# A change to a kernel

A Trainium2 kernel in raw Bass. Each change is traced through the code before it is run; then its result is given, and at the end why.

## The inputs

From the reference program:

~~~python
D_MODEL = 1024
BATCH = 1
SEQ = 512
DEPTH = 2
N_META = 16
Q_BLOCK = 128
GROUP_HEAD_DIM = 64
D_MIX = D_MODEL
ATTN_HEADS = 8
ATTN_HEAD_DIM = 64
D_ATTN = ATTN_HEADS * ATTN_HEAD_DIM
D_CONV = D_MIX // 4
D_SC = D_MIX - D_ATTN - D_CONV
CONV_KERNEL = 31
SC_KERNEL = 3
D_FF = 2816
FFN_KERNEL = 3
RMS_EPS = 1e-6
LN_EPS = 1e-5
IN_SPLITS = (D_ATTN, D_ATTN, D_ATTN, ATTN_HEADS,
             D_CONV, D_CONV,
             D_SC, D_SC, D_SC)
D_IN = sum(IN_SPLITS)
NEG_INF = -1e30
HEAD_DIM = 64
N_HEADS = D_MODEL // HEAD_DIM
N_MIXERS = 4
GROUP_HEADS = N_HEADS // N_MIXERS
GROUP_WIDTH = GROUP_HEADS * HEAD_DIM
D_FF_2 = 4 * D_MODEL
NORM_EPS = 1e-6
NEG_INF_2 = -1e30
FORCE = 1e30
TINY = 1e-30
N_BUCKETS = 32
MAX_DISTANCE = 128
N_BIAS_HEADS = 3 * GROUP_HEADS
MOBA_BLOCK = 256
MOBA_TOPK = 3
MOBA_Q_CHUNK = 64
NSA_KV_DIM = HEAD_DIM
CMP_LEN = 32
CMP_STRIDE = 16
CMP_HIDDEN = 256
SLC_LEN = 64
SLC_TOPN = 4
WINDOW = 512
DIFF_HALF = HEAD_DIM // 2
D_IN_2 = sum(SPLIT_SIZES)
def setup_inputs(seed=0):
    out = dict(first_inputs(seed))
    for name, value in second_inputs(seed + 1).items():
        if name != "x":
            out[name + "_2"] = value
    return out
def setup_inputs(seed=0):
    import zlib
    import numpy as np
    out = dict(_drawn_inputs(seed))
    spreads = {}
    factors = {'a_ln_b': 3.727,
     'norm_attn_2': 2.803,
     'cmp_pos_k_2': 8.0,
     'cmp_pos_v_2': 6.96,
     'cmp_k_w1_2': 3.24,
     'cmp_k_w2_2': 3.237,
     'diff_lambda_2': 8.0,
     'diff_subln_2': 4.67}
    for name, (base, spread) in spreads.items():
        noise = np.random.default_rng([zlib.crc32(name.encode()), seed]).standard_normal(out[name].shape)
        drawn = base * np.exp(spread * noise) if base else spread * noise
        out[name] = jnp.asarray(drawn.astype(out[name].dtype))
    for name, factor in factors.items():
        out[name] = (out[name] * factor).astype(out[name].dtype)
    return out
~~~

## The kernel

This version passes the check below. Parts that the changes do not touch are left out, as marked.

~~~python
from contextlib import ExitStack, nullcontext
import numpy as np
import concourse.bass as bass
from concourse import mybir
F32 = mybir.dt.float32
F32R = mybir.dt.float32r
ALU = mybir.AluOpType
ACT = mybir.ActivationFunctionType
AX_X = mybir.AxisListType.X
P = 128
D = 1024
KD = D // P
DEPTH = 2
# ... lines 14 to 16 left out
NEG = 1e30
DH = 64
# ... lines 19 to 25 left out
TB = SEQ
HEADS_B = 4
FF2 = 4096
N_CMP = 31
CMP_LEN, CMP_STRIDE, CMP_HID = 32, 16, 256
N_BUCKETS = 32
N_SLC, SLC_LEN, SLC_TOP = 8, 64, 4
# ... lines 33 to 35 left out
SLOT = 16 * UNIT
class Signal:
    def __init__(self, sem, per_layer, step=1):
        self.sem, self.per_layer, self.step = sem, per_layer, step
    def at(self, layer, n):
        return layer * (self.per_layer * self.step) + n * self.step
def pass_waits(eng, S):
    eng.sem_inc(S["passed"], 1)
# ... lines 44 to 53 left out
        self.nc, self.ctx = nc, ctx
    def sb(self, name, shape, dtype=F32):
        return self.ctx.enter_context(self.nc.sbuf_tensor(name, shape, dtype))
# ... lines 57 to 60 left out
    count, src = source
# ... lines 62 to 91 left out
    for c, (b_hi, _) in enumerate(b):
        mm = nc.tensor.matmul(out[c], a_lo, b_hi, start=False, stop=stop)
# ... lines 94 to 103 left out
def norm_stage(nc, S, layer, use, T, x, gain, out, residual=None, plain=False):
    ps, sq, rstd = S["psum"], S["scratch"], S["rstd"]
# ... lines 106 to 109 left out
        def _(act):
            for k in range(KD):
                nc.scalar.activation(sq[:, k, 0:T], x[:, k, 0:T], ACT.Square).then_inc(S["squared"].sem, 1)
            act.wait_ge(S["summed"].sem, S["summed"].at(layer, use + 1))
            nc.scalar.activation(split(rstd[:, 0:T], T), banks(ps, 0, T), ACT.Ln,
                                 bias=S["eps6"][:, 0:1]).then_inc(S["rooted"].sem, 1)
            act.wait_ge(S["rooted"].sem, S["rooted"].at(layer, use + 1))
            nc.scalar.activation(rstd[:, 0:T], rstd[:, 0:T], ACT.Exp, scale=-0.5).then_inc(S["rstd_ready"].sem, 1)
            if in_parts:
                for k in range(KD):
                    act.wait_ge(S["scaled"].sem, S["scaled"].at(layer, KD * use + k + 1))
                    nc.scalar.activation(out[0][:, k, 0:T], sq[:, k, 0:T], ACT.Copy).then_inc(S["rounded"].sem, 1)
        @block.tensor
        def _(pe):
            for k in range(KD):
                pe.wait_ge(S["squared"].sem, S["squared"].at(layer, KD * use + k + 1))
                for c, (c0, cn) in enumerate(chunks(T)):
                    last = nc.tensor.matmul(ps[:, c, 0:cn], S["mean_mat"][:, :], sq[:, k, c0:c0 + cn],
                                            start=(k == 0), stop=(k == KD - 1))
            last.then_inc(S["summed"].sem, 1)
        @block.vector
        def _(dve):
            dve.wait_ge(S["rstd_ready"].sem, S["rstd_ready"].at(layer, use + 1))
            for k in range(KD + 2):
                if k < KD:
                    nc.vector.scalar_tensor_tensor(out=value[:, k, 0:T], in0=x[:, k, 0:T], scalar=gain[:, k:k + 1],
                                                   in1=rstd[:, 0:T], op0=ALU.mult,
                                                   op1=ALU.mult).then_inc(S["scaled"].sem, 1)
                if k >= 2 and residual is not None:
                    dve.wait_ge(S["scaled"].sem, S["scaled"].at(layer, KD * use + k - 1))
                    nc.vector.tensor_tensor(residual[:, k - 2, 0:T], residual[:, k - 2, 0:T], out[:, k - 2, 0:T], ALU.add)
                elif k >= 2 and in_parts:
                    dve.wait_ge(S["rounded"].sem, S["rounded"].at(layer, KD * S["split_norm"][use] + k - 1))
                    nc.vector.tensor_tensor(out[1][:, k - 2, 0:T], sq[:, k - 2, 0:T],
                                            out[0][:, k - 2, 0:T].bitcast(F32), ALU.subtract)
def linear_stage(nc, S, W, layer, T, weights, slots, x, base, mm_base, part_base, free_base, then,
                 units=KD, tile_parts=1, evacuate="copy", out=None, out_parts=None):
    ps, mm_done, free, w_lo = S["psum"], W["mm_done"], S["psum_free"], W["w_lo"]
# ... lines 148 to 156 left out
        def _(sp):
            ring_feed(sp, W, layer, base, w_lo, lambda j: j * per_slot + (part_base + per_slot),
                      (slots, weights), then)
        @block.tensor
        def _(pe):
            with pe.Fori(0, rounds) as it:
                for j in range(4):
                    b, first, last = j // tile_parts, j % tile_parts == 0, (j + 1) % tile_parts == 0
                    if first:
                        pe.wait_ge(free.sem, free.at(layer, it * bufs + (free_base + b + 1)))
                    pe.wait_ge(w_lo.sem, w_lo.at(layer, it * 4 + (part_base + j + 1)))
                    for k in range(units):
                        kx, cols = (j % tile_parts) * units + k, slice(k * UNIT, (k + 1) * UNIT)
                        mm = product(nc, [ps[:, wide * b + c, 0:cn] for c, (_, cn) in enumerate(chunks(T))],
                                     (W["hi"][:, j % 2, cols], W["lo"][:, j % 2, cols]),
                                     [(x_hi[:, kx, c0:c0 + cn], x_lo[:, kx, c0:c0 + cn]) for c0, cn in chunks(T)],
                                     first and k == 0, last and k == units - 1)
                    mm.then_inc(mm_done.sem, 1)
# ... lines 175 to 237 left out
def fox_stage(nc, S, layer, M):
    ps, ident = S["psum"], S["ident"]
# ... lines 240 to 248 left out
        M[x] for x in ("meta_q", "meta_n", "meta_top", "meta_sum", "meta_p", "meta_pt"))
    scored, maxed, joined, split_top, turned, rows_out = (
        S[x] for x in ("fx_scored", "fx_maxed", "fx_joined", "fx_split_top", "fx_turned", "fx_rows_out"))
    score_t, probs, mixed, copied, logged, inverted, scaled = (
        S[x] for x in ("fx_score_t", "fx_probs", "fx_mixed", "fx_copied", "fx_logged", "fx_inverted", "fx_scaled"))
# ... lines 254 to 269 left out
    with nc.Block() as block:
        @block.tensor
        def _(pe):
            def score(pair, u):
# ... lines 274 to 286 left out
                for h in range(2):
                    rows = slice(DH * h, DH * (h + 1))
# ... lines 289 to 295 left out
            def transposed(pair, jj):
# ... lines 297 to 314 left out
                for h in range(2):
                    rows = slice(DH * h, DH * (h + 1))
# ... lines 317 to 375 left out
        def _(act):
# ... lines 377 to 386 left out
            def log_sums(pair):
# ... lines 388 to 390 left out
                for h in range(2):
                    rows, other = slice(DH * h, DH * (h + 1)), slice(DH * (1 - h), DH * (2 - h))
# ... lines 393 to 416 left out
        def _(dve):
# ... lines 418 to 450 left out
            def copy_mixed(pair):
                dve.wait_ge(mixed.sem, mixed.at(layer, K * (pair + 1)))
                for h in range(2):
                    rows = slice(DH * h, DH * (h + 1))
# ... lines 455 to 460 left out
            for pair in range(PAIRS):
# ... lines 462 to 466 left out
                else:
# ... lines 468 to 480 left out
                    for h in range(2):
                        rows = slice(DH * h, DH * (h + 1))
# ... lines 483 to 486 left out
        def _(pool):
# ... lines 488 to 491 left out
            pass_waits(pool, S)
            for part, w in enumerate((qk_hi, qk_lo)):
                for h in range(2):
                    rows = slice(DH * h, DH * (h + 1))
# ... lines 496 to 499 left out
            pass_waits(pool, S)
            for pair in range(PAIRS):
                pool.wait_ge(copied.sem, copied.at(layer, pair + 1))
# ... lines 503 to 519 left out
def in_stage_a(nc, S, W, layer, A, M):
    ps, mm_done, w_lo = S["psum"], W["mm_done"], W["w_lo"]
# ... lines 522 to 541 left out
    with nc.Block() as block:
        @block.sync
        def _(sp):
            full = W["full"]
            for j in range(12):
                sp.wait_ge(w_lo.sem, w_lo.at(layer, 2 * j + 2 if j < 5 else QK + 2 * (j - 5)))
                src = A["win"][layer, j + 2] if j < 10 else A["wout"][layer, j - 10]
                sp.dma_start(W["tiles"][:, j % 2, :], src).then_inc(full[j % 2], 16)
        @block.tensor
        def _(pe):
# ... lines 552 to 568 left out
            pass_waits(pe, S)
# ... lines 570 to 611 left out
        def _(act):
# ... lines 613 to 656 left out
            for half in range(2):
                nc.scalar.activation(f_rows[64 * half:64 * half + HEADS_A, :], fx[:, :], ACT.Copy).then_inc(f_step.sem, 1)
# ... lines 659 to 771 left out
def head_norm_stage(nc, S, layer, M):
    ps, y, sq = S["psum"], M["y"], S["scratch"]
# ... lines 774 to 776 left out
        S[x] for x in ("hn_sq", "hn_pe", "hn_ln", "hn_root", "hn_dve", "hn_high"))
    with nc.Block() as block:
        @block.tensor
        def _(pe):
            for k in range(KD):
                pe.wait_ge(hn_sq.sem, hn_sq.at(layer, k + 1))
                if k >= 4:
                    pe.wait_ge(hn_ln.sem, hn_ln.at(layer, k - 3))
                for c, (c0, cn) in enumerate(chunks(TA)):
                    mm = nc.tensor.matmul(ps[:, 2 * (k % 4) + c, 0:cn], S["mean64"][:, :], sq[:, k, c0:c0 + cn],
                                          start=True, stop=True)
                mm.then_inc(hn_pe.sem, 1)
        @block.scalar
        def _(act):
            for k in range(KD):
                nc.scalar.activation(sq[:, k, :], y[:, k, :], ACT.Square).then_inc(hn_sq.sem, 1)
            for k in range(KD):
                act.wait_ge(hn_pe.sem, hn_pe.at(layer, k + 1))
                nc.scalar.activation(split(sq[:, k, :], TA), banks(ps, 2 * (k % 4), TA), ACT.Ln,
                                     bias=S["eps6"][:, 0:1]).then_inc(hn_ln.sem, 1)
            for k in range(KD + 2):
                if k < KD:
                    act.wait_ge(hn_ln.sem, hn_ln.at(layer, k + 1))
                    nc.scalar.activation(sq[:, k, :], sq[:, k, :], ACT.Exp, scale=-0.5).then_inc(hn_root.sem, 1)
                if k >= 2:
                    act.wait_ge(hn_dve.sem, hn_dve.at(layer, k - 1))
                    nc.scalar.activation(u_hi[:, k - 2, :], y[:, k - 2, :], ACT.Copy).then_inc(hn_high.sem, 1)
        @block.vector
        def _(dve):
            for k in range(KD + 2):
                if k < KD:
                    dve.wait_ge(hn_root.sem, hn_root.at(layer, k + 1))
                    nc.vector.scalar_tensor_tensor(out=y[:, k, :], in0=y[:, k, :], scalar=g[:, k:k + 1],
                                                   in1=sq[:, k, :], op0=ALU.mult,
                                                   op1=ALU.mult).then_inc(hn_dve.sem, 1)
                if k >= 2:
                    dve.wait_ge(hn_high.sem, hn_high.at(layer, k - 1))
                    nc.vector.tensor_tensor(u_lo[:, k - 2, :], y[:, k - 2, :], u_hi[:, k - 2, :].bitcast(F32),
                                            ALU.subtract)
def up_stage_a(nc, S, W, layer, A, M, hid):
    ps, mm_done, w_lo = S["psum"], W["mm_done"], W["w_lo"]
    u_hi, u_lo = M["u"]
    free, convolved, activated, gated = S["psum_free"], S["ff_conv"], S["ff_act"], S["ff_gated"]
    multiplied, high_out = S["ff_mult"], S["ff_high"]
# ... lines 821 to 824 left out
    with nc.Block() as block:
        @block.sync
        def _(sp):
            ring_feed(sp, W, layer, base, w_lo, lambda j: j * 2 + (part_base + 2),
                      (FF_PAIRS, lambda j: A["wup"][layer, j]), lambda j: A["wdown"][layer, j])
        @block.tensor
        def _(pe):
            with pe.Fori(0, rounds) as it:
                for j in range(4):
                    pe.wait_ge(free.sem, free.at(layer, it * 4 + (free_base + j + 1)))
                    pe.wait_ge(w_lo.sem, w_lo.at(layer, it * 4 + (part_base + j + 1)))
                    for k in range(KD):
                        cols = slice(k * UNIT, (k + 1) * UNIT)
                        mm = product(nc, [ps[:, 2 * j + c, 0:cn] for c, (_, cn) in enumerate(chunks(TA))],
                                     (W["hi"][:, j % 2, cols], W["lo"][:, j % 2, cols]),
                                     [(u_hi[:, k, c0:c0 + cn], u_lo[:, k, c0:c0 + cn]) for c0, cn in chunks(TA)],
                                     k == 0, k == KD - 1)
                    mm.then_inc(mm_done.sem, 1)
        @block.scalar
        def _(act):
# ... lines 845 to 847 left out
            def step(it, last):
                for j in range(4):
# ... lines 850 to 853 left out
                    nc.scalar.activation(split(z_pad[:, j, TAPS_SHORT - 1:TAPS_SHORT - 1 + TA], TA),
                                         banks(ps, 2 * j, TA), ACT.Copy).then_inc(free.sem, 1)
                    if j % 2 == 1:
                        act.wait_ge(convolved.sem, convolved.at(layer, it * 4 + (4 + j)))
                        nc.scalar.activation(cv[:, j - 1, :], cv[:, j - 1, :], ACT.Silu).then_inc(activated.sem, 1)
                        act.wait_ge(multiplied.sem, multiplied.at(layer, it * 2 + (j // 2 + 1)))
                        nc.scalar.activation(hid[0][:, it * 2 + j // 2, :], cv[:, j, :], ACT.Copy).then_inc(high_out.sem, 1)
# ... lines 861 to 866 left out
        def _(dve):
            def low(it, j):
                weight_low(nc, dve, W, layer, j % 2, (j // 2) % 2, (j % 2) * LOT, LOT, it * 4 + (part_base + j + 1))
            def step(it, last):
                for j in range(4):
# ... lines 872 to 885 left out
                    if j % 2 == 1:
                        dve.wait_ge(activated.sem, activated.at(layer, m + 1))
                        dve.wait_ge(convolved.sem, convolved.at(layer, it * 4 + (4 + j + 1)))
                        nc.vector.tensor_tensor(cv[:, j, :], cv[:, j - 1, :], cv[:, j, :],
                                                ALU.mult).then_inc(multiplied.sem, 1)
# ... lines 891 to 897 left out
def first_stack(nc, G, A, h):
    with ExitStack() as ctx:
        sb = Scope(nc, ctx).sb
        def sem(name):
            return ctx.enter_context(nc.semaphore(name))
        def signal(name, per_layer, step=1):
            return Signal(sem(name), per_layer, step)
# ... lines 905 to 914 left out
        M = {"col": col, "steps": STEPS_A, "strip": strip, "strip_meta": strip_meta, "fixed": fixed}
        ring = {"tiles": G["ring"], "full": [sem(f"slot{s}_full_a") for s in range(2)],
                "mm_done": signal("mm_done_a", MM_A), "per_layer": SLOTS_A,
                "w_hi": signal("w_hi_a", LOTS_A), "w_lo": signal("w_lo_a", LOTS_A)}
        S = dict(G["consts"])
        S.update(
            psum=G["psum"], rstd=rstd, ones=ones, split_norm={0: 0, 2: 1},
# ... lines 922 to 934 left out
        for name in ("hn_sq", "hn_pe", "hn_ln", "hn_root", "hn_dve", "hn_high"):
            S[name] = signal(name, KD)
        for name, per in (("scored", 20), ("maxed", 20), ("joined", 4), ("split_top", 8), ("turned", 4), ("rows_out", 4),
                          ("score_t", 20), ("probs", 20), ("mixed", 20), ("copied", 4), ("logged", 8), ("inverted", 4),
                          ("scaled", 4)):
            S["fx_" + name] = signal("fx_" + name, per)
        consts_in, masks_in = sem("consts_in_a"), sem("masks_in_a")
        with nc.Block() as block:
            @block.sync
            def _(sp):
                sp.dma_start(G["ring"][:, 0, 0:8 * P], A["fixed_a"]).then_inc(consts_in, 16)
# ... lines 946 to 951 stand in the diff
            @block.scalar
            def _(act):
                act.wait_ge(consts_in, 16)
                nc.scalar.activation(fixed[:, :], G["ring"][:, 0, 0:8 * P], ACT.Copy)
        def weight_parts(scope, name, units=KD):
            hi, lo = scope.parts(name, 2, units * UNIT)
            return {**ring, "hi": hi, "lo": lo}
        def mixer(layer, scope):
# ... lines 960 to 972 left out
            with nc.Block() as block:
                @block.sync
                def _(sp):
                    sp.dma_start(cols[:, :], A["cols_a"][layer]).then_inc(S["cols_in"].sem, 16)
                    first_slots(sp, ring, lambda j: A["win"][layer, j])
                    sp.wait_ge(S["cols_in"].sem, S["cols_in"].at(layer, 1))
                    pass_waits(sp, S)
                @block.tensor
                def _(pe):
                    pe.sem_inc(ring["mm_done"].sem, 2)
                @block.vector
                def _(dve):
                    nc.vector.memset(M["a_pad"][:, :, 0:TAPS_LONG - 1], 0.0)
                    nc.vector.memset(M["p_pad"][:, :, 0:TAPS_SHORT - 1], 0.0)
                @block.gpsimd
                def _(pool):
                    ones = M["v"][:, :, :, DH:2 * DH].rearrange("p j n d -> p (j n) d")
                    nc.gpsimd.memset(ones, 1.0)
                    nc.gpsimd.memset(M["f_rows"][:, :].bitcast(F32), 0.0)
                    for w in M["qk"]:
                        nc.gpsimd.memset(w[:, 8 * TA:8 * TA + P].bitcast(F32), 0.0)
            with ExitStack() as inner:
                local = Scope(nc, inner)
# ... lines 996 to 999 left out
                    def _(pool):
                        for w in M["u_wide"]:
                            nc.gpsimd.memset(w[:, KD * TA:KD * TA + P].bitcast(F32), 0.0)
# ... lines 1003 to 1005 left out
            with ExitStack() as inner:
                local = Scope(nc, inner)
# ... lines 1008 to 1014 left out
            with ExitStack() as inner:
                local = Scope(nc, inner)
# ... lines 1017 to 1021 left out
        def glu(layer, scope):
            with ExitStack() as up_scope:
                hid = scope.parts("hid_a", FF_PAIRS, TA)
                local = Scope(nc, up_scope)
                M["u"] = local.parts("u_up_a", KD, TA)
                with ExitStack() as inner:
                    S["scratch"] = Scope(nc, inner).sb("squares_up_a", [P, KD, TA])
                    norm_stage(nc, S, layer, 2, TA, h, col("ffn_pre"), M["u"])
# ... lines 1030 to 1035 stand in the diff
                up_stage_a(nc, S, weight_parts(local, "w_up_a"), layer, A, M, hid)
            y = scope.sb("y_down_a", [P, KD, TA])
            with ExitStack() as inner:
                linear_stage(nc, S, weight_parts(Scope(nc, inner), "w_down_a", 11), layer, TA,
# ... lines 1040 to 1043 left out
        with nc.Fori(0, DEPTH) as layer:
# ... lines 1045 to 1053 left out
NEAR = 2 * P
ROW_LEN = 3 * P
FAR_LEN = 1024
# ... lines 1057 to 1063 left out
CMP_PAD = 32
# ... lines 1065 to 1073 left out
N_FIXED_B = 14 * P
# ... lines 1075 to 1080 left out
    + [{"q": F_NSQ + n, "k": "slc", "v": V_SLC, "strip": 4 + 2 * n, "y": Y_NS + n, "gate": 2 + n, "onto": True,
        "selected": True} for n in range(2)])
STEPS_B, HALF_ROW = 4, 48
# ... lines 1084 to 1103 stand in the diff
                sp.dma_start(h[:, :, :], A["x"]).then_inc(loaded, 16)
# ... lines 1105 to 1138 stand in the diff
                                          rows_of[:, c * ROW_LEN:(c + 1) * ROW_LEN], start=True, stop=True)
                mm.then_inc(multiplied, 1)
                for c in range(2):
# ... lines 1142 to 1160 stand in the diff
        @block.scalar
# ... lines 1162 to 1168 stand in the diff
                act.dma_start(M["strips"][:, hd, :].rearrange("p (a c) -> p a c", a=2), src).then_inc(consts_in, 16)
def project_stage_b(nc, S, W, layer, A, M):
    ps, mm_done, w_lo = S["psum"], W["mm_done"], W["w_lo"]
    u_hi, u_lo = M["u"]
    fm_hi, fm_lo, plain, v = *M["fm"], M["plain"], M["v"]
# ... lines 1174 to 1179 left out
    with nc.Block() as block:
        @block.sync
        def _(sp):
            for js in range(2, 14):
                sp.wait_ge(w_lo.sem, w_lo.at(layer, 2 * (js - 1)))
                src = A["win_b"][layer, js] if js < 8 else A["wv_b"][layer, js - 8] if js < 12 else A["wcmp"][layer, js - 12]
                sp.dma_start(W["tiles"][:, js % 2, :], src).then_inc(W["full"][js % 2], 16)
# ... lines 1187 to 1192 stand in the diff
                        pe.wait_ge(low_out.sem, low_out.at(layer, L_SPLIT.index(p - 4) + 1))
                    else:
                        pe.wait_ge(high_out.sem, high_out.at(layer, p - 3))
# ... lines 1196 to 1219 left out
        def _(act):
            def high(p):
                act.wait_ge(W["full"][p // 2 % 2], slot_full(W, layer, p // 4 * 2, 0))
                act.wait_ge(mm_done.sem, mm_done.at(layer, used(p - 2) if p >= 2 else MM0))
                nc.scalar.activation(W["hi"][:, p % 2, :], W["tiles"][:, p // 2 % 2, p % 2 * n:(p % 2 + 1) * n],
                                     ACT.Copy).then_inc(W["w_hi"].sem, 1)
            def heads(dst, i, n_pairs, src):
                at = v[:, i, dst:dst + 192 * n_pairs].rearrange("p (n g d) -> p n g d", n=n_pairs, g=3)[:, :, 0:3:2, :]
                return nc.scalar.activation(at, src, ACT.Copy)
            high(0)
# ... lines 1230 to 1236 stand in the diff
                out = plain[:, p, :] if p < 4 else plain[:, 4, :] if p == L_CMP else fm_hi[:, L_SPLIT.index(p), :]
                scale = DH ** -0.5 if p in L_QUERY else (DH // 2) ** -0.5 if p in L_HALF_QUERY else 1.0
                nc.scalar.activation(out, ps[:, p % 4, :], ACT.Copy, scale=scale).then_inc(high_out.sem, 1)
# ... lines 1240 to 1257 left out
        def _(dve):
# ... lines 1259 to 1262 left out
            for p in range(LOTS - 2):
                low(p + 2)
                if p in L_SPLIT:
                    at = L_SPLIT.index(p)
                    dve.wait_ge(high_out.sem, high_out.at(layer, p + 1))
                    scale = DH ** -0.5 if p in L_QUERY else (DH // 2) ** -0.5 if p in L_HALF_QUERY else 1.0
                    nc.vector.scalar_tensor_tensor(out=fm_lo[:, at, :], in0=ps[:, p % 4, :], scalar=scale,
                                                   in1=fm_hi[:, at, :].bitcast(F32), op0=ALU.mult,
# ... lines 1271 to 1276 stand in the diff
                    nc.gpsimd.memset(groups[:, :, n_, 1, :], 1.0)
EXP_BOUND, GELU_BOUND = 40.0, 25.0
STICK_UNITS = [(it, st) for it in range(2) for st in (3, 2, 1, 0)]
def stick_stage(nc, S, ring, layer, A, M):
    ps, w, mm_done, plain, v, col, y = S["psum"], ring["tiles"], ring["mm_done"], M["plain"], M["v"], M["col"], M["y"]
# ... lines 1282 to 1286 left out
    xb, hg, hgv = M["xb"], M["hg"], M["hgv"]
# ... lines 1288 to 1295 left out
    with nc.Block() as block:
        @block.sync
        def _(sp):
            ring_feed(sp, ring, layer, base, mm_done, lambda j: j + (mm_base + 1),
                      (4, lambda j: A["wcmp"][layer, j]), lambda j: A["wout_b"][layer, j])
        @block.tensor
        def _(pe):
            def compress(kv, s):
                if s == 0:
                    pe.wait_ge(blocks_in.sem, blocks_in.at(layer, kv + 1))
                pe.wait_ge(ring["full"][s], slot_full(ring, layer, base, kv))
# ... lines 1307 to 1314 left out
            def z_term(g):
                it, st = STICK_UNITS[g]
                if g >= 3:
                    pe.wait_ge(weight.sem, weight.at(layer, g - 2))
                    pass_waits(pe, S)
                for hh in range(2):
                    rows = slice(DH * hh, DH * (hh + 1))
# ... lines 1322 to 1324 left out
            def logits(g):
# ... lines 1326 to 1328 left out
                pass_waits(pe, S)
# ... lines 1330 to 1332 left out
                        nc.tensor.matmul(out[:, P * (jt - st):n], M["neg_ones"][:, :], term(jt)[:, hh, :],
                                         start=False, stop=False, skip_group_check=True)
                    nc.tensor.matmul(out[:, 0:P], ident_r, mask_r, start=False, stop=False, skip_group_check=True)
                    mm = nc.tensor.matmul(out, M["tri"][:, :], term(st)[:, hh, :], start=False, stop=True,
                                          skip_group_check=True)
                mm.then_inc(logit.sem, 1)
            def mix(g):
# ... lines 1340 to 1343 left out
                pass_waits(pe, S)
                for hh in range(2):
                    rows = slice(DH * hh, DH * (hh + 1))
# ... lines 1347 to 1407 left out
        def _(dve):
# ... lines 1409 to 1431 left out
                nc.vector.tensor_tensor(diag, diag, M["mask01"][:, :].unsqueeze(1).to_broadcast([P, 2, P]),
                                        ALU.mult).then_inc(softplus.sem, 1)
            bound_of(0)
            bound_of(1)
            for kv in range(2):
                rows = slice(64 * kv, 64 * kv + 64)
# ... lines 1438 to 1454 left out
            nc.vector.memset(hgv[:, :, :], 0.0).then_inc(cleared.sem, 1)
            nc.vector.memset(M["v_cmp"][:, :, :], 0.0).then_inc(cleared.sem, 1)
# ... lines 1457 to 1494 left out
            for h in range(HEADS_B):
                rows = slice(CMP_PAD * h, CMP_PAD * (h + 1))
                nc.vector.tensor_copy(M["v_cmp"][rows, h // 2, DH * (h % 2):DH * (h % 2 + 1)], ps[rows, 7, 192:192 + DH])
            dve.wait_ge(mixed.sem, mixed.at(layer, U))
            nc.vector.tensor_copy(y[:, Y_SB + 1, :], ps[:, 6, :])
def attend_stage_b(nc, S, layer, M):
    ps, ident, fix = S["psum"], S["ident"], M["fix"]
    fm, crossed, v, y, strips = M["fm"], M["crossed"], M["v"], M["y"], M["strips"]
    prob, junk, top, top_turned, top_rows, sums, part_y, gate = (
        M[x] for x in ("prob", "junk", "top", "top_turned", "top_rows", "sums", "part_y", "gate"))
    cn, cmax, csum, pc, k_cmp, v_cmp = (M[x] for x in ("cn", "cmax", "csum", "pc", "k_cmp", "v_cmp"))
    imp, gt, eq, rank = (M[x] for x in ("imp", "gt", "eq", "rank"))
    scored, maxed, joined, split_top, turned, rows_out = (
        S["at_" + x] for x in ("scored", "maxed", "joined", "split_top", "turned", "rows_out"))
    score_t, biased, probs, mixed, copied, logged, inverted, pooled = (
# ... lines 1510 to 1515 left out
    def rows(u, h):
        at = DH * h + 32 * u.get("half", 0)
# ... lines 1518 to 1532 left out
    with nc.Block() as block:
        @block.tensor
        def _(pe):
            def score(n, step):
# ... lines 1537 to 1541 left out
                if step == 0 and n:
                    pe.wait_ge(rows_out.sem, rows_out.at(layer, n))
                    side_read(n - 1)
                pass_waits(pe, S)
# ... lines 1546 to 1558 left out
            def turn_top(n):
# ... lines 1560 to 1564 left out
                mm.then_inc(turned.sem, 1)
            def side(n):
                if n == 0:
                    pe.wait_ge(side_dve.sem, side_dve.at(layer, D_C0 + 8))
                    pass_waits(pe, S)
# ... lines 1570 to 1576 left out
                        mm = nc.tensor.matmul(ps[:, 1, N_SLC * i:N_SLC * (i + 1)], pc[:, P * i:P * (i + 1)], M["cover"][:, :],
                                              start=True, stop=True)
# ... lines 1579 to 1593 left out
            def transposed(n, step):
# ... lines 1595 to 1601 left out
                if step == 0:
                    pe.wait_ge(rows_out.sem, rows_out.at(layer, n + 1))
                pass_waits(pe, S)
# ... lines 1605 to 1615 left out
            def mix(n, step):
# ... lines 1617 to 1619 left out
                if step == 0 and n:
                    pe.wait_ge(copied.sem, copied.at(layer, n))
                    pe.wait_ge(logged.sem, logged.at(layer, 2 * n))
                pass_waits(pe, S)
# ... lines 1624 to 1645 left out
            for n in range(6):
                if n >= 2:
                    pe.wait_ge(gate_out.sem, gate_out.at(layer, n - 1))
                pass_waits(pe, S)
# ... lines 1650 to 1666 left out
        def _(act):
# ... lines 1668 to 1699 left out
            nc.scalar.activation(M["gate_rows"][0:12, :], ps[0:12, 4, :], ACT.Copy).then_inc(side_act.sem, 1)
            act.wait_ge(side_dve.sem, side_dve.at(layer, D_C0 + 3))
            nc.scalar.activation(cn[:, :], cn[:, :], ACT.Exp).then_inc(side_act.sem, 1)
            for n in range(6):
                act.wait_ge(gate_pe.sem, gate_pe.at(layer, n + 1))
                nc.scalar.activation(gate[:, n, :], ps[:, 4 + n % 2, :], ACT.Copy).then_inc(gate_out.sem, 1)
            act.wait_ge(side_pe.sem, side_pe.at(layer, C_TURNED))
            nc.scalar.activation(pc[:, :], ps[:, 1, :], ACT.Copy).then_inc(side_act.sem, 1)
# ... lines 1708 to 1719 left out
        def _(dve):
# ... lines 1721 to 1725 left out
            def maxima(n, step):
                u, i = UNITS_B[n], K - 1 - step
                w = P * (i + 1)
                near, far = min(w, NEAR), w - min(w, NEAR)
# ... lines 1730 to 1734 left out
                pass_waits(dve, S)
# ... lines 1736 to 1746 left out
            def split_maxima(n):
                dve.wait_ge(maxed.sem, maxed.at(layer, K * (n + 1)))
                dve.wait_ge(joined.sem, joined.at(layer, n + 1))
                if n:
                    dve.wait_ge(turned.sem, turned.at(layer, n))
# ... lines 1752 to 1764 left out
            def rows_of_maxima(n):
                dve.wait_ge(turned.sem, turned.at(layer, n + 1))
                nc.vector.tensor_copy(top_rows[:, :], ps[:, 0, :]).then_inc(rows_out.sem, 1)
# ... lines 1768 to 1775 left out
            def copy_mixed(n):
# ... lines 1777 to 1787 left out
                last.then_inc(copied.sem, 1)
# ... lines 1789 to 1808 left out
                    then(nc.vector.tensor_tensor(by_i, by_i, M["valid"][:, :].unsqueeze(2).to_broadcast([P, 4, HEADS_B]), ALU.mult))
# ... lines 1810 to 1816 left out
                then(nc.vector.tensor_tensor(flat, ps[:, 1, 0:4 * N_SLC], M["imp_scale"][:, :], ALU.mult))
            def select():
# ... lines 1819 to 1822 left out
                then(nc.vector.tensor_tensor(flat, flat, M["imp_add"][:, :], ALU.add))
                nc.vector.tensor_tensor(gt[:, :, :, :], other, own, ALU.is_gt)
                then(nc.vector.tensor_tensor(eq[:, :, :, :], other, own, ALU.is_equal))
                tri8 = M["tri8"][:, :].rearrange("p (j k) -> p j k", j=N_SLC).unsqueeze(1).to_broadcast(wide)
# ... lines 1827 to 1864 left out
        def _(pool):
# ... lines 1866 to 1870 left out
            for n, u in enumerate(UNITS_B):
                out = part_y[:, :] if u.get("onto") else y[:, u["y"], :]
                pool.wait_ge(copied.sem, copied.at(layer, n + 1))
# ... lines 1874 to 1887 left out
def split_y_stage(nc, S, layer, y, parts):
    y_high = S["y_high"]
    with nc.Block() as block:
        @block.scalar
        def _(act):
            for k in range(KD):
                nc.scalar.activation(parts[0][:, k, :], y[:, k, :], ACT.Copy).then_inc(y_high.sem, 1)
        @block.vector
        def _(dve):
            for k in range(KD):
                dve.wait_ge(y_high.sem, y_high.at(layer, k + 1))
                nc.vector.tensor_tensor(parts[1][:, k, :], y[:, k, :], parts[0][:, k, :].bitcast(F32), ALU.subtract)
def second_stack(nc, G, A, h_all, out):
    h = h_all[:, :, META:TA]
    with ExitStack() as ctx:
        sb = Scope(nc, ctx).sb
        def sem(name):
            return ctx.enter_context(nc.semaphore(name))
        def signal(name, per_layer, step=1):
            return Signal(sem(name), per_layer, step)
        cols = sb("cols_b", [P, N_COLS_B])
        strips = sb("strips", [P, 3 * HEADS_B, 2 * NEAR])
        fixed = sb("fixed_b", [P, N_FIXED_B], F32R)
# ... lines 1911 to 1913 left out
        def col(name):
            return cols[:, COLS_B[name][0]:COLS_B[name][1]]
        M = {"col": col, "strips": strips, "fixed": fixed, "ring": G["ring"],
# ... lines 1917 to 1923 stand in the diff
                            ("cover", [P, N_SLC]), ("imp_scale", [P, 4 * N_SLC]),
# ... lines 1925 to 1932 stand in the diff
        S = dict(G["consts"])
        S.update(
            psum=G["psum"], rstd=sb("rstd_b", [P, TB]), split_norm={0: 0, 1: 1}, rounded=signal("rounded_b", 2 * KD),
# ... lines 1936 to 1942 stand in the diff
            lam_step=signal("lam_step", 5), gelu=signal("gelu", 7), cmp_placed=signal("cmp_placed", 1),
            crossed=signal("crossed", 1), sb_cleared=signal("sb_cleared", 2),
            sb_z=signal("sb_z", 8), sb_bounded=signal("sb_bounded", 8), sb_ln=signal("sb_ln", 16), sb_softplus=signal("sb_softplus", 16),
            sb_logit=signal("sb_logit", 8), sb_weight=signal("sb_weight", 8), sb_mixed=signal("sb_mixed", 8),
            sb_stored=signal("sb_stored", 1), y_high=signal("y_high_b", KD),
            side_pe=signal("side_pe", 8), side_act=signal("side_act", 9), side_dve=signal("side_dve", 21),
            gate_pe=signal("gate_pe", 6), gate_out=signal("gate_out", 6), at_cleared=signal("at_cleared", 2))
        U = len(UNITS_B)
        for name, per in (("scored", U * STEPS_B), ("maxed", U * STEPS_B), ("joined", U), ("split_top", 2 * U), ("turned", U),
                          ("rows_out", U), ("score_t", U * STEPS_B), ("biased", U * STEPS_B), ("probs", U * STEPS_B),
                          ("mixed", U * STEPS_B), ("copied", U), ("logged", 2 * U), ("inverted", U),
                          ("pooled", pool_steps(U))):
            S["at_" + name] = signal("at_" + name, per)
        load_constants_b(nc, A, M)
        def weight_parts(scope, name):
            hi, lo = scope.parts(name, 2, KD * UNIT)
            return {**ring, "hi": hi, "lo": lo}
        def mixer(layer, scope):
# ... lines 1961 to 1972 stand in the diff
                def _(pe):
                    pe.sem_inc(ring["mm_done"].sem, 2)
            with ExitStack() as inner:
                local = Scope(nc, inner)
                M["u"] = local.parts("u_in_b", KD, TB)
                W = weight_parts(local, "w_in_b")
# ... lines 1979 to 1982 left out
            with ExitStack() as inner:
                local = Scope(nc, inner)
# ... lines 1985 to 2000 left out
            with ExitStack() as inner:
                local = Scope(nc, inner)
# ... lines 2003 to 2027 left out
            def _(sp):
                sp.dma_start(cols[:, 0:KD], A["final_g"]).then_inc(final_in, 16)
                sp.wait_ge(final_in, 16)
# ... lines 2031 to 2035 left out
            def _(sp):
                sp.dma_start(out, result[:, :, :]).then_inc(out_done, 16)
                sp.wait_ge(out_done, 16)
def constants_b():
# ... lines 2040 to 2046 left out
    fwd = np.zeros((N_BUCKETS + 1, 1024), np.float32)
# ... lines 2048 to 2057 left out
    turn = np.zeros((P, P))
    for head in range(HEADS_B):
        for block in range(N_CMP):
# ... lines 2061 to 2066 left out
    cover = np.zeros((HEADS_B, CMP_PAD, N_SLC))
# ... lines 2068 to 2073 left out
    out["tri8"] = np.tile((np.arange(8)[None, :] < np.arange(8)[:, None]).reshape(1, -1), (P, 1))
    valid = np.ones((P, 4))
# ... lines 2076 to 2094 left out
    at = np.cumsum([0] + sizes)
# ... lines 2096 to 2185 left out
def build(nc, A, out):
    with ExitStack() as ctx:
        def sb(name, shape):
            return ctx.enter_context(nc.sbuf_tensor(name, shape, F32))
        h = sb("h", [P, KD, TA])
        ring = sb("ring", [P, 2, SLOT])
        psum = ctx.enter_context(nc.psum_tensor("psum", [P, 8, 512], F32))
# ... lines 2193 to 2202 stand in the diff
        second_stack(nc, G, A, h, out)
def kernel(**inputs):
    import concourse.bacc as bacc
# ... lines 2206 to 2210 left out
    A = {k[3:]: nc.dram_tensor(k, v.shape, mybir.dt.from_np(v.dtype), kind="ExternalInput").ap()
# ... lines 2212 to 2217 left out
~~~

## The check

Each version is built for the chip and then run in the instruction-level simulator with its race detector on. The run must end, and the outputs must be finite and agree with the reference within bounds. A version can fail by a data race, a semaphore race, a deadlock, NaN or inf, wrong values, a read of memory that it has not written, or a refusal by the build. The simulator fills memory that was never written with NaN and refuses most reads of bytes that still belong to an earlier tile. The race detector takes semaphore waits and drains, with what follows from them, as order. Queue order serves between TensorE's matmuls and transposes, except in the row-tile case below; on another engine it does not order a compute instruction's write after an earlier compute instruction's read, whatever the distance. It also counts as data races, when nothing orders them, two engines on one PSUM bank and 32-partition quadrant, reads included; two matmuls from different row tiles of one tiling mode into one bank and quadrant; and two Pool instructions in which different Q7 cores both read or both write the same 16 partitions, the cores being counted from each operand's start partition. A wait on an engine's compute instruction covers its earlier compute instructions. Most reads of SBUF or PSUM bytes last written under another tensor's name are refused, padding included.

## Change 1, to the kernel above

~~~diff
--- before.py
+++ after.py
@@ -946,6 +946,7 @@
                 sp.dma_start(strip[:, :], A["mask_a"]).then_inc(masks_in, 16)
                 sp.dma_start(strip_meta[:, :], A["mask_meta"]).then_inc(masks_in, 16)
                 sp.wait_ge(masks_in, 32)
+                sp.wait_ge(G["rows_out"], 32)
             @block.vector
             def _(dve):
                 nc.vector.memset(ones[:, :], 1.0)
@@ -1030,6 +1031,10 @@
                 M["z_pad"] = local.sb("z_pad", [P, 4, TA + TAPS_SHORT - 1])
                 M["cv"] = local.sb("convolved", [P, 4, TA])
                 with nc.Block() as block:
+                    @block.gpsimd
+                    def _(pool):
+                        src = bass.AP(G["near_rows"].tensor, 0, [[ROW_LEN, 6 * HEADS_B], [0, P], [1, ROW_LEN]])
+                        pool.dma_start(G["near_copies"].rearrange("h a p x -> (h a) p x"), src).then_inc(G["copies_out"].sem, 16)
                     @block.vector
                     def _(dve):
                         nc.vector.memset(M["z_pad"][:, :, 0:TAPS_SHORT - 1], 0.0)
@@ -1084,20 +1089,17 @@
 def pool_steps(n):
     return sum(1 + ("gate" in u) + bool(u.get("onto")) for u in UNITS_B[:n])
 def bias_rows_stage(nc, G, A, ctx, h):
-    ps, cbias = G["psum"], G["cbias"]
+    ps, ring = G["psum"], G["ring"]
     def sem(name):
         return ctx.enter_context(nc.semaphore(name))
     loaded, tables_in = sem("loaded"), sem("tables_in")
-    one_row, multiplied, copied, row_out, far_in, turned = (
-        sem("bias_" + x) for x in ("one_row", "multiplied", "copied", "row_out", "far_in", "turned"))
-    near_rows, far_rows = G["near_rows"], G["far_rows"]
+    one_row, multiplied, copied = (sem("bias_" + x) for x in ("one_row", "multiplied", "copied"))
+    rows, far = ring[0:3 * HEADS_B, 1, 0:2 * ROW_LEN], ring[0:HEADS_B, 1, 2 * ROW_LEN:2 * ROW_LEN + FAR_LEN]
     names = ("ident", "mean_mat", "mean256", "mean64")
     with ExitStack() as inner:
         local = Scope(nc, inner)
         table, rows_of = local.sb("table", [N_BUCKETS + 1, 3 * HEADS_B]), local.sb("rows_of", [N_BUCKETS + 1, 2 * ROW_LEN])
-        fwd, turn = local.sb("fwd", [N_BUCKETS + 1, FAR_LEN]), local.sb("turn_blocks", [P, P])
-        rows, far = local.sb("rows", [3 * HEADS_B, 2 * ROW_LEN]), local.sb("far_rows_out", [HEADS_B, FAR_LEN])
-        shifted = local.sb("far_shifted", [P, TB])
+        fwd = local.sb("fwd", [N_BUCKETS + 1, FAR_LEN])
         with nc.Block() as block:
             @block.sync
             def _(sp):
@@ -1105,34 +1107,23 @@
                 for n in names:
                     sp.dma_start(G["consts"][n][:, :], A[n]).then_inc(loaded, 16)
                 sp.wait_ge(copied, 2)
-                sp.dma_start(near_rows, rows[:, :]).then_inc(row_out, 16)
-                sp.dma_start(far_rows, far[:, :]).then_inc(row_out, 16)
-                sp.wait_ge(row_out, 32)
-                for hd in range(HEADS_B):
-                    src = bass.AP(far_rows.tensor, hd * FAR_LEN, [[CMP_STRIDE, CMP_PAD], [1, TB]])
-                    sp.dma_start(shifted[CMP_PAD * hd:CMP_PAD * (hd + 1), :], src).then_inc(far_in, 16)
+                sp.dma_start(G["near_rows"], rows).then_inc(G["rows_out"], 16)
+                sp.dma_start(G["far_rows"], far).then_inc(G["rows_out"], 16)
                 sp.wait_ge(loaded, 16 * (1 + len(names)))
-                src = bass.AP(near_rows.tensor, 0, [[ROW_LEN, 6 * HEADS_B], [0, P], [1, ROW_LEN]])
-                sp.dma_start(G["near_copies"].rearrange("h a p x -> (h a) p x"), src).then_inc(G["copies_out"], 16)
             @block.scalar
             def _(act):
                 act.dma_start(table[0:N_BUCKETS, :], A["rel_bias"]).then_inc(tables_in, 16)
                 act.dma_start(rows_of[:, :], A["onehot_rows"]).then_inc(tables_in, 16)
                 act.dma_start(fwd[:, :], A["onehot_fwd"]).then_inc(tables_in, 16)
-                act.dma_start(turn[:, :], A["turn_blocks"]).then_inc(tables_in, 16)
                 act.wait_ge(multiplied, 1)
-                nc.scalar.activation(rows[:, :].rearrange("p (c n) -> p c n", c=2),
+                nc.scalar.activation(rows.rearrange("p (c n) -> p c n", c=2),
                                      ps[0:3 * HEADS_B, 0:2, 0:ROW_LEN], ACT.Copy).then_inc(copied, 1)
                 act.wait_ge(multiplied, 2)
-                nc.scalar.activation(far[:, :].rearrange("p (c n) -> p c n", c=2), ps[0:HEADS_B, 2:4, :],
+                nc.scalar.activation(far.rearrange("p (c n) -> p c n", c=2), ps[0:HEADS_B, 2:4, :],
                                      ACT.Copy).then_inc(copied, 1)
-                act.wait_ge(turned, 1)
-                act.wait_ge(one_row, 2)
-                nc.scalar.activation(cbias[:, :, :, 0:N_CMP],
-                                     ps[:, 4, :].rearrange("p (i h c) -> p i h c", i=4, h=HEADS_B)[:, :, :, 0:N_CMP], ACT.Copy)
             @block.tensor
             def _(pe):
-                pe.wait_ge(tables_in, 64)
+                pe.wait_ge(tables_in, 48)
                 pe.wait_ge(one_row, 1)
                 for c in range(2):
                     mm = nc.tensor.matmul(ps[0:3 * HEADS_B, c, 0:ROW_LEN], table[:, :],
@@ -1142,19 +1133,13 @@
                     mm = nc.tensor.matmul(ps[0:HEADS_B, 2 + c, :], table[:, HEADS_B:2 * HEADS_B],
                                           fwd[:, 512 * c:512 * (c + 1)], start=True, stop=True)
                 mm.then_inc(multiplied, 1)
-                pe.wait_ge(far_in, 16 * HEADS_B)
-                for i in range(4):
-                    mm = nc.tensor.matmul(ps[:, 4, P * i:P * (i + 1)], shifted[:, P * i:P * (i + 1)], turn[:, :],
-                                          start=True, stop=True)
-                mm.then_inc(turned, 1)
             @block.vector
             def _(dve):
                 nc.vector.memset(table[N_BUCKETS:N_BUCKETS + 1, :], 1.0).then_inc(one_row, 1)
-                nc.vector.memset(cbias[:, :, :, N_CMP:CMP_PAD], -NEG).then_inc(one_row, 1)
                 nc.vector.memset(G["consts"]["eps5"][:, :], 1e-5)
                 nc.vector.memset(G["consts"]["eps6"][:, :], 1e-6)
-N_CONST_LOADS_B = 8 + 3 * HEADS_B
-CONSTS_B = ("tri", "neg_ones", "mask01", "cover", "imp_scale", "imp_add", "tri8", "valid")
+N_CONST_LOADS_B = 9 + 3 * HEADS_B
+CONSTS_B = ("turn_blocks", "tri", "neg_ones", "mask01", "cover", "imp_scale", "imp_add", "tri8", "valid")
 def load_constants_b(nc, A, M):
     consts_in = M["consts_in"]
     with nc.Block() as block:
@@ -1162,7 +1147,7 @@
         def _(act):
             for name in CONSTS_B:
                 act.dma_start(M[name][:, :], A[name]).then_inc(consts_in, 16)
-            act.wait_ge(M["copies_out"], 16)
+            act.wait_ge(M["copies_out"].sem, M["copies_out"].at(DEPTH, 0))
             for hd in range(3 * HEADS_B):
                 src = bass.AP(M["near_copies"].tensor, hd * 2 * P * ROW_LEN + P - 1,
                               [[ROW_LEN - 1, P], [P * ROW_LEN, 2], [1, NEAR]])
@@ -1187,6 +1172,13 @@
             sp.wait_ge(M["consts_in"], 16 * N_CONST_LOADS_B)
         @block.tensor
         def _(pe):
+            pe.wait_ge(M["consts_in"], 16)
+            pe.wait_ge(S["far_in"].sem, S["far_in"].at(layer, HEADS_B))
+            pass_waits(pe, S)
+            for i in range(4):
+                mm = nc.tensor.matmul(ps[:, 7, P * i:P * (i + 1)], M["far_shifted"][:, P * i:P * (i + 1)],
+                                      M["turn_blocks"][:, :], start=True, stop=True)
+            mm.then_inc(S["far_turned"].sem, 1)
             for p in range(FM):
                 if p >= 4:
                     if p - 4 in L_SPLIT:
@@ -1230,7 +1222,11 @@
             high(1)
             act.wait_ge(S["fixed_in"].sem, S["fixed_in"].at(layer, 1))
             nc.scalar.activation(M["fixed"][:, :], M["fixed_staged"], ACT.Copy).then_inc(S["fixed_out"].sem, 1)
-            act.wait_ge(S["fixed_out"].sem, S["fixed_out"].at(layer, 1))
+            act.wait_ge(S["far_turned"].sem, S["far_turned"].at(layer, 1))
+            nc.scalar.activation(M["cbias"][:, :, :, 0:N_CMP],
+                                 ps[:, 7, :].rearrange("p (i h c) -> p i h c", i=4, h=HEADS_B)[:, :, :, 0:N_CMP],
+                                 ACT.Copy).then_inc(S["fixed_out"].sem, 1)
+            act.wait_ge(S["fixed_out"].sem, S["fixed_out"].at(layer, 2))
             for p in range(FM):
                 high(p + 2)
                 act.wait_ge(mm_done.sem, mm_done.at(layer, MM0 + p + 1))
@@ -1271,6 +1267,7 @@
                                                    op1=ALU.subtract).then_inc(low_out.sem, 1)
         @block.gpsimd
         def _(pool):
+            nc.gpsimd.memset(M["cbias"][:, :, :, N_CMP:CMP_PAD], -NEG)
             for at, n_pairs in ((V_MB, 2), (V_DF, 2), (V_SLC, 1), (V_WIN, 1)):
                 groups = v[:, :, at:at + 192 * n_pairs].rearrange("p j (n g d) -> p j n g d", n=n_pairs, g=3)
                 for n_ in range(n_pairs):
@@ -1917,7 +1914,7 @@
              "fix": lambda name: fixed[:, FIXED_B[name][0]:FIXED_B[name][1]]}
         for name, shape in (("gates", [P, 4, 12]), ("lam", [P, 2]), ("lam_products", [P, 64]), ("neg_lam", [P, 1]),
                             ("subln", [P, 1]), ("rank", [P, 4, N_SLC]), ("hg", [P, 2, CMP_PAD]),
-                            ("hgv", [P, 2, P]), ("v_cmp", [P, 2, P]),
+                            ("hgv", [P, 2, P]), ("cbias", [P, 4, HEADS_B, CMP_PAD]), ("turn_blocks", [P, P]), ("v_cmp", [P, 2, P]),
                             ("cmax", [P, 16]), ("csum", [P, 16]), ("top", [P, 2, 6]),
                             ("gelu_u", [P, P]), ("gelu_e", [P, P]), ("gelu_x", [P, P]),
                             ("tri", [P, P]), ("neg_ones", [P, P]), ("mask01", [P, P]),
@@ -1925,8 +1922,7 @@
                             ("imp_add", [P, 4 * N_SLC]), ("tri8", [P, N_SLC * N_SLC]), ("valid", [P, 4])):
             M[name] = sb(name, shape)
         M["k_cmp"] = [sb("k_cmp_" + x, [P, CMP_PAD], F32R) for x in ("hi", "lo")]
-        M["cbias"], M["near_copies"], M["copies_out"], M["consts_in"] = (
-            G["cbias"], G["near_copies"], G["copies_out"], sem("consts_in_b"))
+        M["near_copies"], M["copies_out"], M["consts_in"] = G["near_copies"], G["copies_out"], sem("consts_in_b")
         ring = {"tiles": G["ring"], "full": [sem(f"slot{s}_full_b") for s in range(2)],
                 "mm_done": signal("mm_done_b", MM_B), "per_layer": SLOTS_B,
                 "w_hi": signal("w_hi_b", LOTS_B), "w_lo": signal("w_lo_b", LOTS_B)}
@@ -1936,7 +1932,8 @@
             sq_done=signal("sq_done", 32), sq_high=signal("sq_high", 32), sq_out=signal("sq_out", 2 * (16 + 4)),
             squared=signal("squared_b", 2 * KD), summed=signal("summed_b", 2), rooted=signal("rooted_b", 2),
             rstd_ready=signal("rstd_ready_b", 2), scaled=signal("scaled_b", 2 * KD), cols_in=signal("cols_in_b", 1, 16),
-            fixed_in=signal("fixed_in_b", 1, 16), fixed_out=signal("fixed_out_b", 1),
+            fixed_in=signal("fixed_in_b", 1, 16), fixed_out=signal("fixed_out_b", 2),
+            far_in=signal("far_in_b", HEADS_B, 16), far_turned=signal("far_turned_b", 1),
             psum_free=signal("psum_free_b", (8 + 4) + 2 * (16 + 4) + 2 * (8 + 2)),
             pj_high=signal("pj_high", 16), pj_low=signal("pj_low", len(L_SPLIT)), pj_tm=signal("pj_tm", 16),
             blocks_in=signal("blocks_in", 2), hidden=signal("hidden", 1), projected=signal("projected", 1),
@@ -1961,12 +1958,16 @@
             M["fm"] = scope.parts("fm", F_TILES, TB)
             M["v"], M["plain"] = scope.sb("v_tm", [P, 4, V_ALL]), scope.sb("plain", [P, 6, TB])
             M["fixed_staged"] = M["plain"][:, :, :].rearrange("p j t -> p (j t)")[:, 0:N_FIXED_B]
+            M["far_shifted"] = M["plain"][:, :, :].rearrange("p j t -> p (j t)")[:, N_FIXED_B:N_FIXED_B + TB]
             with nc.Block() as block:
                 @block.sync
                 def _(sp):
                     sp.dma_start(cols[:, :], A["cols_b"][layer]).then_inc(S["cols_in"].sem, 16)
                     first_slots(sp, ring, lambda j: A["win_b"][layer, j])
                     sp.dma_start(M["fixed_staged"], A["fixed_b"]).then_inc(S["fixed_in"].sem, 16)
+                    for hd in range(HEADS_B):
+                        src = bass.AP(G["far_rows"].tensor, hd * FAR_LEN, [[CMP_STRIDE, CMP_PAD], [1, TB]])
+                        sp.dma_start(M["far_shifted"][CMP_PAD * hd:CMP_PAD * (hd + 1), :], src).then_inc(S["far_in"].sem, 16)
                     sp.wait_ge(S["cols_in"].sem, S["cols_in"].at(layer, 1))
                     pass_waits(sp, S)
                 @block.tensor
@@ -2193,10 +2194,11 @@
         consts = {n: sb(n, [P, P]) for n in ("ident", "mean_mat", "mean256", "mean64")}
         consts["eps5"], consts["eps6"] = sb("eps5", [P, 1]), sb("eps6", [P, 1])
         consts["passed"] = ctx.enter_context(nc.semaphore("passed"))
-        G = {"ring": ring, "psum": psum, "consts": consts, "cbias": sb("cbias", [P, 4, HEADS_B, CMP_PAD]),
+        G = {"ring": ring, "psum": psum, "consts": consts,
              "near_rows": nc.dram_tensor("near_rows", (3 * HEADS_B, 2 * ROW_LEN), F32, kind="Internal").ap(),
              "near_copies": nc.dram_tensor("near_copies", (3 * HEADS_B, 2, P, ROW_LEN), F32, kind="Internal").ap(),
-             "copies_out": ctx.enter_context(nc.semaphore("copies_out")),
+             "copies_out": Signal(ctx.enter_context(nc.semaphore("copies_out")), 1, 16),
+             "rows_out": ctx.enter_context(nc.semaphore("rows_out")),
              "far_rows": nc.dram_tensor("far_rows", (HEADS_B, FAR_LEN), F32, kind="Internal").ap()}
         bias_rows_stage(nc, G, A, ctx, h)
         first_stack(nc, G, A, h)
~~~

### Trace

1. Hunks in order.
 - First block of `first_stack`: sync also waits `G["rows_out"]` ≥ 32.
 - `glu`: a Pool DMA copies `near_rows` to `near_copies`, `copies_out` +16, once per layer.
 - `bias_rows_stage`: `rows` and `far` become views of ring slot 1. `shifted`, `turn`, the bank 4 matmuls, `cbias`, `row_out`, `far_in` and `turned` go. `tables_in` falls to 48.
 - Constants: 9 plus 12 loads, `turn_blocks` first; `copies_out` wait becomes `at(DEPTH, 0)`.
 - `project_stage_b`: PE waits, four matmuls into bank 7, an ACT copy to `cbias`, a Pool memset of its tail.
 - `second_stack`: `cbias` and `turn_blocks` tensors, `far_in`, `far_turned`, `fixed_out` 2, `far_shifted` over `plain`.
 - `build`: `copies_out` becomes a Signal, `rows_out` is new.

2. Do the ring views fit and survive? `rows` takes 12 partitions and columns 0 to 768 of slot 1; `far` takes 4 partitions and columns 768 to 1792. `SLOT` is `16 * UNIT`; `UNIT` is on a line left out, but the weights use `KD * UNIT` cut against 128-wide operands, so 2048 is consistent. ACT writes them, `copied` reaches 2, sync waits 2 and issues the two stores. The next ring write is `A["fixed_a"]` into slot 0, disjoint. Slot 1 is refilled by `first_slots` on sync, after `sp.wait_ge(G["rows_out"], 32)`. Two stores give exactly 32, so both have landed. The ring stays one tensor, so no foreign name appears.

3. Remaining counts in the bias stage. `tables_in`: table, rows_of, fwd give 48, and PE waits 48. `one_row`: one increment, wait 1. `multiplied`: 2 increments, waits 1 and 2. `loaded` is unchanged. The removed `turned` and `far_in` waits leave with their increments. This part closes.

4. The new copy in `glu`: source strides `[[384, 24], [0, 128], [1, 384]]` cover 24 * 384 = 9216 elements of `near_rows`, whose size is 12 * 768 = 9216. The destination is 24 x 128 x 384, each element once. It has 3072 rows of 1536 bytes; the slowest dim 24 gives k = 12, so about 256 per engine, far from the limits. A plain copy is legal on the Pool queue. Source bytes landed before the sync wait in step 2, given that Blocks join the engines, which the printed passing code relies on everywhere.

5. How often does it run? `glu(layer, scope)` is reached under `nc.Fori(0, DEPTH)` with DEPTH = 2; the call itself is on lines left out, but the wait `at(DEPTH, 0)` = 2 * 16 = 32 presumes one issue per layer. Trip 0: the DMA writes all of `near_copies`, `copies_out` climbs to 16. Trip 1: the same instruction writes the same 12 * 2 * 128 * 384 elements again, `copies_out` climbs to 32. What orders write 1 after write 0? The printed block has no `pool.wait_ge` before the DMA or after it. The only wait on `copies_out` is in `load_constants_b`, after both. The name `copies_out` was used nowhere in `first_stack` before, so unchanged hidden lines there are not expected to hold a wait on it.

6. Could queue order or the loop serve? The Trainium skill's DMA page says that two DMAs through the same queue start in order but that the earlier one need not have finished writing, and that nothing orders them across the 16 engines; only the full completion semaphore does. Every other printed DMA's completion is waited for explicitly inside its phase (`masks_in`, `cols_in`, `fixed_in`), which suggests that a Block's end is not relied on for a DMA's landing. So queue order does not order the two writes of `near_copies`. Both carry the same values, so numbers do not change, but the check counts accesses, not values. If a Block's end does not order them either, this is a write-write race in DRAM.

7. `copies_out` itself: 32 is the total of both increments, so reaching it needs both. The strip loads after that wait read landed data.

8. `consts_in` in the project stage. ACT issues nine loads in `CONSTS_B` order and then, after `copies_out`, twelve strips, each +16 on one semaphore, total 336. PE does `pe.wait_ge(M["consts_in"], 16)` and then reads `M["turn_blocks"]`. Must the first 16 be `turn_blocks`'s own? The skill's DMA page warns that with two DMAs in flight on one semaphore, the later one's engine completions can fill the count. Nine are in flight, so 16 can be made of parts of `tri` and others. The wait for the full `16 * N_CONST_LOADS_B` is on sync, at the end of its part of the block, and does not hold PE. In layer 0 this is a wait that different increments can meet, and the read of `turn_blocks` hangs on it. In layer 1 the total is already reached.

9. `far_shifted`: columns 1792 to 2304 of 3072 in `plain`, inside rows 3 and 4, disjoint from `fixed_staged`. Four DMAs of 32 partitions fill it; `far_in.at(layer, 4)` is the total, 64 then 128. Furthest source element: 3 * 1024 + 31 * 16 + 511 = 4079 < 4096. In this stage ACT overwrites `plain` rows 3 and 4 only in its loop, after `far_turned`, an increment on the last matmul. That closes.

10. Bank 7: four 128-column matmuls with `start=True`, disjoint columns and nothing accumulated, so clearing the bits does no harm. ACT reads after `far_turned`. A later PE write to bank 7 follows a `high_out` wait whose ACT instructions come after that read, since PE at p = 4 waits `high_out` for p - 3 or a low that follows it. `fixed_out` is 2 per layer, wait `at(layer, 2)`; closes. The Pool memset writes only column 31 of `cbias`, ACT columns 0 to 30.

11. Space: removed from the bias scope and moved `cbias` balance; the added persistent tensor is `turn_blocks`, 512 bytes per partition. The total cannot be formed from the printed lines.

12. Weighing. Two candidates remain: the repeated DRAM write in `glu` with no wait between trips, met in layer 1 of the first stack, and the shared `consts_in` threshold of 16, met later in the project stage of the second stack. Both rest on DMA completions not being ordered by their queue. The earlier is the copy, so the expected first report is a data race on `near_copies`, with a semaphore race on `consts_in` as the next candidate.

Verdict before the run: it fails with a data race (chance of passing: 20 in 100).

### Result

The version failed with a semaphore race.

~~~text
SemaphoreRace: PE (I-13983) waits for semaphore $162 consts_in_b >= 16, which can be met by Activation (I-6244) (incremented it to 16) and also by Activation (I-6265) (incremented it to 336): on hardware the wait may pass after either.
~~~

## Trying a fix

Step 8 found it: PE I-13983 waits for $162 `consts_in_b` ≥ 16; Activation I-6244 and I-6265, reaching 16 and 336, are loads in flight together. PE must wait for all 21 increments, which needs no new semaphore. Steps 5 and 6's `near_copies` writes get a wait too.

~~~diff
--- before.py
+++ after.py
@@ -1034,4 +1034,5 @@
                     @block.gpsimd
                     def _(pool):
+                        pool.wait_ge(G["copies_out"].sem, G["copies_out"].at(layer, 0))
                         src = bass.AP(G["near_rows"].tensor, 0, [[ROW_LEN, 6 * HEADS_B], [0, P], [1, ROW_LEN]])
                         pool.dma_start(G["near_copies"].rearrange("h a p x -> (h a) p x"), src).then_inc(G["copies_out"].sem, 16)
@@ -1173,5 +1174,5 @@
         @block.tensor
         def _(pe):
-            pe.wait_ge(M["consts_in"], 16)
+            pe.wait_ge(M["consts_in"], 16 * N_CONST_LOADS_B)
             pe.wait_ge(S["far_in"].sem, S["far_in"].at(layer, HEADS_B))
             pass_waits(pe, S)
~~~

The value 336 needs every constant and strip load, so no subset meets the PE wait, and none of those loads depends on PE. The Pool wait is for 0 in layer 0 and 16 in layer 1, each met by copies already issued, so it cannot deadlock and it orders the two writes. No SBUF space is added. A fault in the reuse of bank 7 or in a left-out reader of `cbias` could still show, but the printed counts close. Chance of passing: 85 in 100.

The patched version passed the check.

The run confirms the two hunks together, in the simulator only; the version was not run on a chip. The full-count wait cures the reported fault but orders more than needed: PE's matmuls now wait for the strips too, which a semaphore for `turn_blocks` alone would avoid. The `near_copies` hunk was not tested alone. "each met by copies already issued" is false for layer 0: its wait for 0 needs none. "none of those loads depends on PE" is too wide: the strips come from rows that PE multiplied in `bias_rows_stage`. They do not depend on PE's part of `project_stage_b`, which is what the wait needs.

## Why change 1 failed

The rule that decides the case is in the message and in the Trainium skill's DMA page: DMAs on one queue are not ordered in completion, and increments of others in flight can fill a shared count. A chip is therefore exposed to stale `turn_blocks` in layer 0; that outcome was not run. Before the change, PE waited for all four table loads, `tables_in` at 64, and the printed `consts_in` wait was for the full total.

The trace in hindsight. Step 8 found the reported fault, but step 12 ranked it second. Its nine in flight is also short: nothing in `load_constants_b` waits for the first nine to land, so once the `copies_out` wait has passed the twelve strips can be in flight too.

Step 6 named a write-write race on `near_copies`. The failing run had passed both trips of the copy and reported only the semaphore race, and the patched version has a wait there. That queue order alone does not order the two writes holds. That a loop or Block edge gives no order was inferred, and the premise for it is false: the `consts_in` loads are issued in the block of `load_constants_b` and waited for in `project_stage_b`, and `fixed_in` too is waited for in a later block than the one that issues its load. Both trips also write identical values from an unchanging `near_rows`. Step 8's wait for 16 of 336 should have ranked first.

Step 10's order holds as far as the printed lines go, though PE's next write of bank 7 is on lines left out: the first `high_out` increment comes after ACT's read of bank 7 in ACT's own order, so PE's wait at p = 4, direct or through `low_out`, covers that read.

To carry over. When a change adds a wait for part of the total of a semaphore that several DMAs increment, ask whether any other DMA in flight could supply that count; being issued first on the queue does not reserve the first 16. Rank such a fault above one that rests on a guess about loop or block edges.
